# A change to a kernel

A Trainium2 kernel in raw Bass. Each change is traced through the code before it is run; then its result is given, and at the end why.

## The inputs

From the reference program:

~~~python
D_MODEL = 1024
BATCH = 1
SEQ = 256
DEPTH = 2
DEC_BATCH = 8
DEC_SEQ = 1
PAST_LEN = 2048
PAGE_SIZE = 128
N_META = 16
NH_M = 4
DH_M = 128
W_M = NH_M * DH_M
MLSTM_CHUNK = 128
C_CONV = 512
CONV_W = 31
H_A = 8
KV_A = 2
DH_A = 64
ROT_DIM = DH_A // 4
ROPE_THETA = 500000.0
WINDOW = 128
ATTN_BLOCK = WINDOW
D_FF = 2816
FFN_CONV_W = 3
IN_SIZES = (W_M, W_M, W_M, NH_M, NH_M, W_M, C_CONV, C_CONV, H_A * DH_A, KV_A * DH_A, KV_A * DH_A, 3 * D_MODEL)
IN_COLS = sum(IN_SIZES)
RMS_EPS = 1e-6
LN_EPS = 1e-5
kernel_name = "hybrid_mlstm_conformer_swa_step"
_drawn_inputs = setup_inputs
def setup_inputs(seed: int = 0) -> dict:
    key = jax.random.key(seed)
    ks = list(jax.random.split(key, 40))
    def nrm(shape, scale):
        return scale * jax.random.normal(ks.pop(), shape, jnp.float32)
    wb = min(WINDOW, PAST_LEN)
    d = {}
    d['x_prompt'] = nrm((BATCH, SEQ, D_MODEL), 1.0)
    d['x_sample'] = nrm((DEC_BATCH, DEC_SEQ, D_MODEL), 1.0)
    d['state_mlstm_c'] = nrm((DEPTH, DEC_BATCH, NH_M, DH_M, DH_M), 0.05)
    d['state_mlstm_n'] = nrm((DEPTH, DEC_BATCH, NH_M, DH_M), 0.1)
    d['state_mlstm_m'] = nrm((DEPTH, DEC_BATCH, NH_M), 1.0)
    d['state_conv'] = nrm((DEPTH, DEC_BATCH, CONV_W - 1, C_CONV), 0.5)
    d['cache_swa_k'] = nrm((DEPTH, DEC_BATCH, wb, KV_A, DH_A), 1.0)
    d['cache_swa_v'] = nrm((DEPTH, DEC_BATCH, wb, KV_A, DH_A), 1.0)
    d['state_ffn_conv'] = nrm((DEPTH, DEC_BATCH, FFN_CONV_W - 1, D_FF), 1.0)
    d['meta_tokens'] = nrm((N_META, D_MODEL), 1.0)
    d['norm1_g'] = 1.0 + nrm((DEPTH, D_MODEL), 0.02)
    d['w_in'] = nrm((DEPTH, D_MODEL, IN_COLS), D_MODEL ** -0.5)
    d['b_igate'] = nrm((DEPTH, NH_M), 0.1)
    d['b_fgate'] = 3.0 + nrm((DEPTH, NH_M), 0.5)
    d['w_mlstm_out'] = nrm((DEPTH, W_M, D_MODEL), W_M ** -0.5)
    d['w_dconv'] = nrm((DEPTH, CONV_W, C_CONV), CONV_W ** -0.5)
    d['b_dconv'] = nrm((DEPTH, C_CONV), 0.02)
    d['ln_conv_g'] = 1.0 + nrm((DEPTH, C_CONV), 0.02)
    d['ln_conv_b'] = nrm((DEPTH, C_CONV), 0.02)
    d['w_conv_out'] = nrm((DEPTH, C_CONV, D_MODEL), C_CONV ** -0.5)
    d['attn_sinks'] = nrm((DEPTH, H_A), 0.5)
    d['w_attn_out'] = nrm((DEPTH, H_A * DH_A, D_MODEL), (H_A * DH_A) ** -0.5)
    d['b_merge'] = nrm((DEPTH, 3 * D_MODEL), 0.02)
    d['w_out'] = nrm((DEPTH, D_MODEL, D_MODEL), D_MODEL ** -0.5)
    d['norm2_g'] = 1.0 + nrm((DEPTH, D_MODEL), 0.02)
    d['w_ffn_gate'] = nrm((DEPTH, D_MODEL, D_FF), D_MODEL ** -0.5)
    d['w_ffn_up'] = nrm((DEPTH, D_MODEL, D_FF), D_MODEL ** -0.5)
    d['w_ffn_conv'] = nrm((DEPTH, FFN_CONV_W, D_FF), FFN_CONV_W ** -0.5)
    d['b_ffn_conv'] = nrm((DEPTH, D_FF), 0.02)
    d['w_ffn_down'] = nrm((DEPTH, D_FF, D_MODEL), D_FF ** -0.5)
    d['final_norm_g'] = 1.0 + nrm((D_MODEL,), 0.02)
    return d
def setup_inputs(seed=0):
    import zlib
    import numpy as np
    out = dict(_drawn_inputs(seed))
    spreads = {}
    factors = {'attn_sinks': 5.553, 'b_merge': 3.838, 'final_norm_g': 2.797}
    for name, (base, spread) in spreads.items():
        noise = np.random.default_rng([zlib.crc32(name.encode()), seed]).standard_normal(out[name].shape)
        drawn = base * np.exp(spread * noise) if base else spread * noise
        out[name] = __import__('jax').numpy.asarray(drawn.astype(out[name].dtype))
    for name, factor in factors.items():
        out[name] = (out[name] * factor).astype(out[name].dtype)
    return out
~~~

## The kernel

This version passes the check below. Parts that the changes do not touch are left out, as marked.

~~~python
from contextlib import ExitStack
import numpy as np
import concourse.bass as bass
from concourse import mybir
F32 = mybir.dt.float32
F32R = mybir.dt.float32r
ALU = mybir.AluOpType
ACT = mybir.ActivationFunctionType
AX = mybir.AxisListType
P = 128
D_MODEL = 1024
SEQ = 256
DEPTH = 2
NS = 8
PAST_LEN = 2048
N_META = 16
# ... lines 17 to 26 left out
ROT_DIM = DH_A // 4
# ... lines 28 to 30 left out
FFN_CONV_W = 3
RMS_EPS = 1e-6
LN_EPS = 1e-5
NP = N_META + SEQ
T = NP + NS
KD = D_MODEL // P
KC = C_CONV // P
KF = D_FF // P
BLOCKS = [(0, 128), (128, 128), (256, 16)]
# ... lines 40 to 70 left out
def constants():
# ... lines 72 to 77 left out
    half = ROT_DIM // 2
# ... lines 79 to 139 left out
PIECES = weight_pieces()
N_PIECES = len(PIECES)
# ... lines 142 to 146 left out
STEP = {(p[0], p[1]): n for n, p in reversed(list(enumerate(PIECES)))}
KEPT_FROM = N_META - (FFN_CONV_W - 1)
# ... lines 149 to 159 left out
ACT_NO, DVE_NO = {}, {}
# ... lines 161 to 167 left out
SQ_STEPS = 2 * KD - 2
# ... lines 169 to 185 left out
BANK, BEFORE = {}, {}
_last = {}
for _k in TILES:
    _t = TILE_NO[_k]
    BANK[_k] = _t % 3 if _t < WIDE_FROM else (_t - WIDE_FROM + 3) % 6
    BEFORE[_k] = _last.get(BANK[_k])
    _last[BANK[_k]] = _k
GATES_1, GATES_2 = 34, ML_AT[-1]
OPENED = [t for t in range(3 * KD) if GATES_1 < STEP["g", t] < ML_AT[0]]
UNOPENED = [(16, 20), (12, 16), (0, 8)]
assert sorted(OPENED + [t for a, b in UNOPENED for t in range(a, b)]) == list(range(3 * KD))
def splits_first(n):
    if n >= STEP["gate", 0]:
# ... lines 199 to 203 left out
for _n, _p in enumerate(PIECES):
    _old = SPLIT_THROUGH[_n - SLOTS] if _n >= SLOTS else 0
    SPLIT_THROUGH.append(_old + 1)
# ... lines 207 to 212 stand in the diff
     b_igate, b_fgate, w_mlstm_out, w_dconv, b_dconv, ln_g, ln_b, w_conv_out, attn_sinks, w_attn_out, b_merge,
     w_out, norm2_g, w_ffn_gate, w_ffn_up, w_ffn_conv, b_ffn_conv, w_ffn_down, final_g, consts) = ins
    (y_prompt, y_sample, p_c, p_n, p_m, p_conv, p_k, p_v, p_ffn, s_c, s_n, s_m, s_conv, s_k, s_v, s_ffn) = outs
    with ExitStack() as ctx:
# ... lines 217 to 233 left out
        small = sb("small", [P, 128])
        mask_r = sb("mask_r", [P, P + SOURCE_COLS], F32R)
        ones_r = sb("ones_r", [P, P], F32R)
        zone = {}
# ... lines 238 to 240 left out
        def at(name, shape, offset_floats, dt=F32):
            size = int(np.prod(shape[1:]))
            assert offset_floats + size <= arena_floats, (name, offset_floats, size)
            zone[name] = (offset_floats, offset_floats + size)
            return nc.alloc_sbuf_tensor_at(name, shape, dt, offset=arena_at + 4 * offset_floats)
        TK = KC * T
        gates = at("gates", [P, 24, T], 0)
        h_full = at("h_full", [P, KD, T], KD * T)
        rms = at("rms", [P, T], 16 * T)
        rms_inv = at("rms_inv", [P, T], 17 * T)
# ... lines 251 to 286 left out
        zb_end = o
# ... lines 288 to 292 left out
        squares = at("squares", [P, 2, T], zb + 2 * T)
# ... lines 294 to 303 left out
        assert o <= zb_end
        zc = zb_end
# ... lines 306 to 317 left out
        ml_lo = at("ml_lo", [P, NH_M, T], o, F32R)
        lf_row = at("lf_row", [4, T], o)
        b_row = at("b_row", [4, NP], o + T)
# ... lines 321 to 327 stand in the diff
        dw_b = at("dw_b", [P, NH_M, 2 * NS], o); o += 2 * NH_M * NS
        c_prompt = at("c_prompt", [P, NH_M, P], o); o += W_M
        assert o <= zone["cache_k_rows"][0]
        vd = [at(f"vd{i}", [STACK, NS, P], zone[z][0], F32R) for i, z in enumerate(("cache_v_rows", "ml_lo"))]
        n_rows = at("n_rows", [36, P], zone["km_rows"][0])
        conv_std = at("conv_std", [P, 2, T], zone["km_rows"][0] + P)
        o = zone["o_sig"][0]
# ... lines 335 to 340 left out
        gate_buf = at("gate_buf", [P, 4, T], zone["o_sig"][0])
        last_gates = at("last_gates", [P, 10, KF], zone["ml_hi"][0])
        gate_raw = at("gate_raw", [P, 2, T], zone["ml_hi"][0] + 480)
        ffn_rms = at("ffn_rms", [P, T], zone["ml_lo"][0])
        ffn_rms_inv = at("ffn_rms_inv", [P, T], zone["ml_lo"][0] + T)
        xg_hi = at("xg_hi", [P, KD, T], zone["km_t"][0], F32R)
# ... lines 347 to 352 stand in the diff
        unit_small = [small[:, 80 + 16 * i:96 + 16 * i] for i in range(2)]
        samp_small = small[0:64, 112:120]
# ... lines 355 to 360 stand in the diff
        def vcol(name, i=0, n=1):
            a = VEC_AT[name][0] + i
            return vec[:, a:a + n]
        counts = {}
        def sem(name, per_layer, before=0):
            s = ctx.enter_context(nc.semaphore(name))
            counts[name] = (per_layer, before)
            return s
        def value(name, l, k):
            per_layer, before = counts[name]
            return l * per_layer + before + k
# ... lines 372 to 374 left out
        raw_in = [sem(f"raw_in{i}", RAW_THROUGH[N_PIECES - SLOTS + i]) for i in range(SLOTS)]
# ... lines 376 to 382 left out
        c_in = [sem(f"c_in{i}", 32) for i in range(2)]
        cm_in = sem("cm_in", 16 * 9)
        shifted = sem("shifted", 64)
# ... lines 386 to 392 stand in the diff
        x_turned = sem("x_turned", 0, KD)
        squares_summed = sem("squares_summed", 4, 2)
        conv_turned = sem("conv_turned", 3)
# ... lines 396 to 413 left out
        num_done = sem("num_done", 4)
        dots_done = sem("dots_done", 4)
        m_spread = sem("m_spread", 1)
# ... lines 417 to 423 stand in the diff
        rms_ready = sem("rms_ready", 2)
        h_hi_ready = sem("h_hi_ready", 2 * KD)
        vec_ready = sem("vec_ready", 3)
# ... lines 427 to 455 left out
        gate_first = sem("gate_first", KF)
        last_gate_kept = sem("last_gate_kept", KF)
# ... lines 458 to 464 stand in the diff
        h_ready = sem("h_ready", KD)
        h_lo_ready = sem("h_lo_ready", 2 * KD)
# ... lines 467 to 500 left out
        w_split = [sem(f"w_split{i}", SPLIT_THROUGH[N_PIECES - SLOTS + i]) for i in range(SLOTS)]
# ... lines 502 to 511 left out
        ident, ones = con("ident"), con("ones")
# ... lines 513 to 547 left out
        def _(sp):
            sp.dma_start(const[:, 0:2 * P], consts[:, 0:2 * P]).then_inc(const_in, 16)
            sp.dma_start(x_rows[0:N_META, 0, :], meta).then_inc(x_in, 16)
            sp.dma_start(x_rows[N_META:P, 0, :], x_prompt[0, 0:P - N_META, :]).then_inc(x_in, 16)
            sp.dma_start(x_rows[:, 1, :], x_prompt[0, P - N_META:2 * P - N_META, :]).then_inc(x_in, 16)
            sp.dma_start(x_rows[0:N_META, 2, :], x_prompt[0, SEQ - N_META:SEQ, :]).then_inc(x_in, 16)
            sp.dma_start(x_rows[N_META:N_META + NS, 2, :], x_sample[:, 0, :]).then_inc(x_in, 16)
            for l in range(DEPTH):
# ... lines 556 to 616 left out
                def lay_out_cm():
                    sp.wait_ge(cm_rest, value("cm_rest", l, 3))
                    with nc.allow_non_contiguous_dma(reason="a few rows"):
                        for blk, ns, t0, nt, c in SOURCES:
                            for part in range(3):
                                sp.dma_start(cm_rows[part:P:32, c:c + nt].bitcast(F32), cm_parts[:, part, t0:NP].bitcast(F32)).then_inc(cm_in, 16)
# ... lines 623 to 634 left out
                def store_ffn():
                    sp.wait_ge(gate_rows_ready, value("gate_rows_ready", l, 1))
                    sp.dma_start(p_ffn[l, 0].rearrange("w (c p) -> (w c) p", p=P), gate_rows[0:2 * KF, 0, :]).then_inc(stored, 16)
                    for b in range(NS):
                        half, r = divmod((b + 2) * KF, 5 * KF)
                        sp.dma_start(s_ffn[l, b, 1, :].rearrange("(c p) -> c p", p=P),
                                     gate_rows[r:r + KF, half, :]).then_inc(stored, 16)
# ... lines 642 to 647 left out
                other = {0: [load_norm], 3: [load_vectors], 6: [load_states], 14: [store_conv], 24: [store_kv], 28: [store_m],
# ... lines 649 to 652 left out
                         90: [shift_windows], 132: [store_ffn], N_PIECES - 2: [stores_done]}
                for n in range(N_PIECES):
                    for move in other.get(n, ()):
                        move()
                    used = RUNS_THROUGH[n - SLOTS] if n >= SLOTS else RUNS_THROUGH[n - SLOTS + N_PIECES] - N_RUNS
                    sp.wait_ge(runs_done, value("runs_done", l, used))
# ... lines 659 to 671 stand in the diff
            pe.wait_ge(const_in, 16)
            pe.wait_ge(x_in, 16 * 5)
            for c in range(KD):
                if c >= 4:
                    pe.wait_ge(took_dve, c - 3)
                turn(work[c % 4][:, 0:P], x_rows[:, 0, c * P:(c + 1) * P], ident)
                turn(work[c % 4][:, P:2 * P], x_rows[:, 1, c * P:(c + 1) * P], ident)
                turn(work[c % 4][:, 2 * P:T], x_rows[0:T - 2 * P, 2, c * P:(c + 1) * P], ident[0:T - 2 * P, 0:T - 2 * P])\
                    .then_inc(x_turned, 1)
            def sum_squares(i, f, ready):
                pe.wait_ge(squared, ready)
                mm(work[0][:, f:T], ones[:, 0:P], squares[:, 1 - i, f:T], start=(i == 0), stop=(i == 1), skip_group_check=True)\
                    .then_inc(squares_summed, 1)
            pe.wait_ge(took_dve, 5)
            for c in range(KD):
                pe.wait_ge(x_squared, c + 1)
# ... lines 688 to 693 stand in the diff
                    mm(work[1][:, 0:KD], vec_raw[0:KD, 0, :], ident[0:KD, 0:KD], start=True, stop=True).then_inc(vec_turned, 1)
                def turn_vectors():
                    pe.wait_ge(vec_in, value("vec_in", l, 16 * VEC_DMAS))
# ... lines 697 to 699 left out
                    for i, rows in enumerate(VEC_ROWS):
                        n = sum(w for _, w in rows)
                        m = turn(work[1][:, c0:c0 + n], vec_raw[0:n, i, :], ident[0:n, 0:n])
                        c0 += n
                    m.then_inc(vec_turned, 1)
                    for i, n in enumerate((P, P, NS * 2 * KF - 2 * P)):
                        m = turn(work[2][:, i * P:i * P + n], ffn_raw[0:n, i, :], ident[0:n, 0:n])
                    m.then_inc(vec_turned, 1)
                def sum_norm(norm):
                    sum_squares(0, first_token(l, "out"), value("squared", l, SQ_STEPS * norm + SQ_STEPS - 1))
                    sum_squares(1, first_token(l, "out"), value("squared", l, SQ_STEPS * norm + SQ_STEPS))
                def project(pieces):
                    runs = []
                    for n in pieces:
# ... lines 714 to 717 left out
                        for j, tile in enumerate(tiles):
                            run = next(i for i, x in enumerate(RUNS) if x == (n,) + tile)
                            bank = tile_banks[BANK[tile]]
# ... lines 721 to 724 left out
                            if opens and old is not None:
                                if old in ACT_NO:
                                    pe.wait_ge(took_act, value("took_act", l, ACT_NO[old] + 1))
                                else:
                                    pe.wait_ge(took_dve, value("took_dve", l, DVE_NO[old] + 1))
                            cols = slice(0, 8) if kind == "if" else slice(j * P, (j + 1) * P)
# ... lines 731 to 740 left out
                def products(n, out, hi, lo, ks, opens, closes, first_use):
# ... lines 742 to 745 left out
                    for k in ks:
# ... lines 747 to 762 left out
                        first, last = opens and k == 0, closes and k == nk - 1
# ... lines 764 to 774 left out
                def turn_new_conv():
                    pe.wait_ge(took_dve, value("took_dve", l, DVE_NO["glua", KC - 1] + 1))
# ... lines 777 to 788 left out
                def rotate():
# ... lines 790 to 792 left out
                    for i, bank in enumerate((0, 3, 4, 1, 2)):
# ... lines 794 to 796 left out
                        mm(work[bank][:, 0:T], con("rot"), src, start=True, stop=True).then_inc(rotated, 1)
                def move_f():
                    pe.wait_ge(took_dve, value("took_dve", l, DVE_NO["if", 0] + 1))
                    pe.wait_ge(rope_sin, value("rope_sin", l, 1))
                    mm(work[0][0:64, 0:T], con("sel_f", 8), if_rows[:, :], start=True, stop=True).then_inc(f_moved, 1)
                def turn_kv():
# ... lines 803 to 807 left out
                    turn(work[3][0:NS, 3 * P:4 * P], va_t[:, NP:T], ident).then_inc(kv_turned, 1)
# ... lines 809 to 822 left out
                def turn_sample_scores():
                    pe.wait_ge(s_keys_ready, value("s_keys_ready", l, 1))
                    mm(work[2][0:64, 0:P], s_keys[:, :], ident, start=True, stop=True).then_inc(s_turned, 1)
                def turn_sample_probs():
                    pe.wait_ge(s_self, value("s_self", l, 1))
                    mm(work[1][:, P:P + 64], s_rows[:, 0:P], ident[0:64, 0:64], start=True, stop=True)
                    mm(work[1][:, P + 64:P + 96], con("half", 64), p_self[:, :], start=True, stop=True).then_inc(s_turned, 1)
# ... lines 830 to 879 left out
                def turn_ml(i):
                    t0, n = BLOCKS[i]
# ... lines 882 to 915 left out
                def outer(i):
                    h, half = divmod(i, 2)
# ... lines 918 to 922 left out
                    mm(work[3][:, 0:512], dk_stack[:, h * P:(h + 1) * P],
                       vd[h % 2][:, 4 * half:4 * half + 4, :].rearrange("p b v -> p (b v)"), start=True, stop=True).then_inc(outer_done, 1)
# ... lines 925 to 955 left out
                def nums_prompt(h):
# ... lines 957 to 969 left out
                    for blk, ns, t0, nt, c in SOURCES:
                        m = mm(work[2][:, NP:NP + P + 1], k[blk], v_one[blk], start=(blk == 0), stop=(blk == 2),
                               skip_group_check=True)
# ... lines 973 to 981 left out
                def sum_conv():
                    pe.wait_ge(ml_p_ready, value("ml_p_ready", l, 8))
                    pe.wait_ge(conv_added, value("conv_added", l, 3))
                    mm(work[0][:, 0:T], ones[:, 0:P], conv_total[:, 0, :], start=True, stop=True).then_inc(ln_summed, 1)
                def sum_conv_squares():
                    pe.wait_ge(conv_added, value("conv_added", l, 6))
                    pe.wait_ge(centred, value("centred", l, 4))
                    mm(work[0][:, 0:T], ones[:, 0:P], conv_total[:, 1, :], start=True, stop=True).then_inc(ln_summed, 1)
                def spread_m():
                    pe.wait_ge(ml_p_ready, value("ml_p_ready", l, 8))
                    pe.wait_ge(dw_ready, value("dw_ready", l, 3))
                    mm(work[1][:, 0:T], con("sel32", 4), if_rows[0:4, :], start=True, stop=True).then_inc(m_spread, 1)
                def turn_n():
                    pe.wait_ge(n_kept, value("n_kept", l, 4))
                    pe.wait_ge(c_new, value("c_new", l, 8))
                    mm(work[3][0:36, 0:P], n_all, ident, start=True, stop=True).then_inc(n_turned, 1)
                def spread_inverse():
# ... lines 999 to 1003 left out
                    for h in range(NH_M):
                        mm(work[h][:, 0:T], ones[32 * h:32 * h + 1, 0:P], km_t[32 * h:32 * h + 1, 2, :], start=True, stop=True)\
                            .then_inc(inv_spread, 1)
                def turn_gates():
                    pe.wait_ge(last_gate_kept, value("last_gate_kept", l, KF))
                    for half in range(2):
                        m = turn(work[1][0:110, half * P:(half + 1) * P],
                                 last_gates[:, 5 * half:5 * half + 5, :].rearrange("p t c -> p (t c)"), ident)
                    m.then_inc(gates_turned, 1)
                turn_norm()
                for n in range(N_PIECES):
                    if n in SCORES_AT[1:]:
                        pe.wait_ge(masked, value("masked", l, MASKS_THROUGH[SCORES_AT.index(n) - 1]))
                    if n in GROUPS:
# ... lines 1018 to 1025 stand in the diff
                        turn_conv_history()
                    if n == 8:
                        turn_new_conv()
# ... lines 1029 to 1071 left out
                        turn_n()
                        pick_nums()
                    if n == 58:
# ... lines 1075 to 1090 stand in the diff
            return w_raw[n % SLOTS][:, s], w_hi[n % SLOTS][:, s], w_lo[n % SLOTS][:, s]
        def tile_ready(eng, l, tile):
            eng.wait_ge(runs_done, value("runs_done", l, LAST_RUN[tile] + 1))
        @block.scalar
        def _(act):
            go = nc.scalar.activation
            def root_mean(w_sum, n, eps, src, dst, signal):
                act.wait_ge(*w_sum)
# ... lines 1099 to 1104 stand in the diff
            for c in range(KD):
                act.wait_ge(took_dve, c + 1)
                go(x_squares[:, c, :], x[:, c, :], ACT.Square).then_inc(x_squared, 1)
            act.dma_start(const[:, 2 * P:CONST_COLS], consts[:, 2 * P:CONST_COLS]).then_inc(tables_in, 16)
            for l in range(DEPTH):
# ... lines 1110 to 1113 left out
                def first_norm():
                    root_mean((squares_summed, value("squares_summed", l, 0)), D_MODEL, RMS_EPS, work[0][:, 0:T], rms[:, :], rms_ready)
# ... lines 1116 to 1118 left out
                    for c in range(KD):
                        act.wait_ge(h_ready, value("h_ready", l, c + 1))
                        go(h_hi[:, c, :], h_full[:, c, :], ACT.Copy).then_inc(h_hi_ready, 1)
                def second_norm_hi(c):
                    f = first_token(l, "out")
                    act.wait_ge(took_dve, value("took_dve", l, DVE_NO["out", c] + 1))
                    go(xg_hi[:, c, f:T], x[:, c, f:T], ACT.Copy, scale=vcol("norm2", c)).then_inc(h_hi_ready, 1)
                def take(tile):
                    kind, t = tile
                    f = first_token(l, kind)
                    if kind == "gate":
                        act.wait_ge(took_dve, value("took_dve", l, DVE_NO[tile] + 1))
# ... lines 1131 to 1133 left out
                        go(gate_buf[:, t % 4, f:T], gate_raw[:, t % 2, f:T], ACT.Identity, bias=vcol("b_ffn", t),
                           scale=vcol("w_ffn", 2 * KF + t)).then_inc(gate_first, 1)
# ... lines 1136 to 1153 left out
                def open_gates(view, last):
                    act.wait_ge(took_act, value("took_act", l, ACT_NO[last] + 1))
# ... lines 1156 to 1164 left out
                def take_history():
                    for half in range(2):
                        act.wait_ge(conv_turned, value("conv_turned", l, half + 1))
# ... lines 1168 to 1173 left out
                def take_keys():
                    for half in range(2):
                        act.wait_ge(keys_turned, value("keys_turned", l, half + 1))
                        go(key_t[:, 4 * half:4 * half + 4, :].rearrange("p b k -> p (b k)"), work[1 + half][:, :], ACT.Copy)\
                            .then_inc(keys_ready, 1)
                def take_kv():
# ... lines 1180 to 1184 left out
                    go(va_rows[0:N_META, 2, :], work[4][0:N_META, 2 * P:3 * P], ACT.Copy).then_inc(kv_ready, 1)
                def log_forget():
# ... lines 1187 to 1189 left out
                    go(lf_row[:, :], lf_row[:, :], ACT.Exp, scale=-1.0).then_inc(log_step, 1)
                    act.wait_ge(log_step, value("log_step", l, 2))
                    go(lf_row[:, :], lf_row[:, :], ACT.Ln, bias=1.0).then_inc(log_step, 1)
                    load_table(ACT.Exp, 118)
                def weights_ml():
                    act.wait_ge(row_step, value("row_step", l, 10))
                    go(cdw_row[:, NP:NP + 2 * NS], cdw_row[:, NP:NP + 2 * NS], ACT.Exp).then_inc(dw_ready, 1)
                    go(wt_row[:, :], a_row[:, :], ACT.Exp, bias=cm_last).then_inc(dw_ready, 1)
                    go(if_rows[0:4, :], m_row[:, :], ACT.Exp, scale=-1.0).then_inc(dw_ready, 1)
# ... lines 1199 to 1205 left out
                def exp_sample():
# ... lines 1207 to 1209 left out
                    go(samp_small[:, 3:4], sink_s, ACT.Exp, bias=samp_small[:, 1:2]).then_inc(s_exp, 1)
# ... lines 1211 to 1216 left out
                def exp_unit(u):
# ... lines 1218 to 1222 left out
                    for j in range(R_A):
                        s = scores[0:nq, u % 2, j * nk:(j + 1) * nk]
                        go(s, s, ACT.Exp, bias=sm[0:nq, 4 + j:5 + j], accum_out=sm[0:nq, 8 + j:9 + j]).then_inc(unit_exp, 1)
# ... lines 1226 to 1273 left out
                def silu_conv():
                    for c in range(KC):
                        act.wait_ge(ln_inv, value("ln_inv", l, c + 2))
                        go(uc[:, c, :], uc[:, c, :], ACT.Silu, bias=vcol("ln_b", c)).then_inc(conv_silu, 1)
# ... lines 1278 to 1302 left out
                def silus(n):
                    for kind, t in PIECES[n][4]:
                        f = first_token(l, kind)
                        act.wait_ge(gate_conv, value("gate_conv", l, 4 * t + 4))
                        go(gate_buf[:, t % 4, f:T], gate_buf[:, t % 4, f:T], ACT.Silu).then_inc(gate_silu, 1)
                def act_his(n):
                    for kind, t in PIECES[n][4]:
                        f = first_token(l, kind)
                        act.wait_ge(took_dve, value("took_dve", l, DVE_NO["up", t] + 1))
                        go(act_hi[:, t, f:T], gate_buf[:, t % 4, f:T], ACT.Copy).then_inc(act_hi_ready, 1)
                def take_gate_rows():
                    act.wait_ge(gates_turned, value("gates_turned", l, 1))
                    go(gate_rows[:, :, :].rearrange("p i c -> p (i c)"), work[1][0:110, 0:2 * P], ACT.Copy).then_inc(gate_rows_ready, 1)
# ... lines 1316 to 1320 left out
                for n in range(N_PIECES):
# ... lines 1322 to 1344 left out
                    if n == 10:
                        take_keys()
                        if l == 0:
                            act.wait_ge(tables_in, 16)
                            go(ones_r[:, :], ones[:, 0:P], ACT.Copy).then_inc(masks_ready, 1)
                            for blk, ns, t0, nt, c in SOURCES:
                                w = min(nt, P)
                                go(mask_r[:, P + c:P + c + w], con("pmask")[:, 0:w], ACT.Copy).then_inc(masks_ready, 1)
                                if nt > w:
                                    go(mask_r[:, P + c + w:P + c + nt], ones[:, 0:nt - w], ACT.Copy, scale=0.0).then_inc(masks_ready, 1)
# ... lines 1355 to 1414 left out
                    if kind == "gate":
                        silus(n)
                    if kind == "up":
# ... lines 1418 to 1431 stand in the diff
            for i in range(SLOTS):
                pool.memset(small[:, 120 + i:121 + i], 0.0).then_inc(runs_done, 1)
            for i in range(2):
                pool.memset(small[:, 126 + i:127 + i], 0.0).then_inc(vec_turned, 1)
            pool.memset(vm_rows[:, :, :, P:P + 1], 1.0).then_inc(ones_set, 1)
            for l in range(DEPTH):
# ... lines 1438 to 1456 left out
                def pad_samples():
# ... lines 1458 to 1461 left out
                    tt(v_pad[:, :, :, 0:NS], vm_t[:, :, NP:T].unsqueeze(2).to_broadcast([P, NH_M, 3, NS]),
                       ones[:, 0:96].rearrange("p (h r b) -> p h r b", h=NH_M, r=3), ALU.mult).then_inc(v_padded, 1)
                def spread_queries():
# ... lines 1465 to 1468 left out
                    tt(q_diag[:, 0:NH_M * NS * NS].rearrange("p (h c) -> p h c", h=NH_M)[:, :, 0:NS * NS:NS + 1], qm_t[:, :, NP:T],
                       ones[:, 0:NH_M * NS].rearrange("p (h b) -> p h b", h=NH_M), ALU.mult).then_inc(q_diagonal, 1)
# ... lines 1471 to 1494 left out
        def _(dve):
            tt, ts, stt = nc.vector.tensor_tensor, nc.vector.tensor_scalar, nc.vector.scalar_tensor_tensor
            dve.wait_ge(const_in, 16)
            for c in range(KD):
                dve.wait_ge(x_turned, c + 1)
                dve.tensor_copy(x[:, c, :], work[c % 4][:, 0:T]).then_inc(took_dve, 1)
            def square(c, l, k):
# ... lines 1502 to 1504 left out
                if c == 0:
                    dve.wait_ge(squares_summed, value("squares_summed", l, 2 * k - 2))
                elif c >= 2:
                    dve.wait_ge(squared, value("squared", l, done + 2 * c - 1))
                tt(dst, x[:, c, f:T], x[:, c, f:T], ALU.mult).then_inc(squared, 1)
                if 0 < c < KD - 1:
                    dve.wait_ge(squared, value("squared", l, done + 2 * c))
                    tt(squares[:, 1, f:T], squares[:, 1, f:T], squares[:, 0, f:T], ALU.add).then_inc(squared, 1)
            def inverse_root(w, root, inverse, f):
                dve.wait_ge(rms_ready, w)
                dve.reciprocal(inverse[:, f:T], root[:, f:T]).then_inc(rms_inv_ready, 1)
            for l in range(DEPTH):
# ... lines 1517 to 1520 left out
                def first_norm():
                    inverse_root(value("rms_ready", l, 1), rms, rms_inv, 0)
                    split_lo(2)
                    dve.wait_ge(rms_inv_ready, value("rms_inv_ready", l, 1))
                    dve.wait_ge(vec_ready, value("vec_ready", l, 1))
                    def lo(c):
                        dve.wait_ge(h_hi_ready, value("h_hi_ready", l, c + 1))
                        tt(h_lo[:, c, :], h_full[:, c, :], h_hi[:, c, :].bitcast(F32), ALU.subtract).then_inc(h_lo_ready, 1)
                    for c in range(KD):
                        stt(h_full[:, c, :], x[:, c, :], vcol("norm1", c), rms_inv[:, :], ALU.mult, ALU.mult).then_inc(h_ready, 1)
# ... lines 1531 to 1533 left out
                def second_norm_lo(c):
# ... lines 1535 to 1539 left out
                    stt(xg_lo[:, c, f:T], x[:, c, f:T], vcol("norm2", c), xg_hi[:, c, f:T].bitcast(F32), ALU.mult, ALU.subtract).then_inc(h_lo_ready, 1)
                def take(tile):
# ... lines 1542 to 1544 left out
                    bank = tile_banks[BANK[tile]]
# ... lines 1546 to 1560 left out
                    elif kind in ("yb", "ya"):
# ... lines 1562 to 1567 left out
                        else:
                            dve.wait_ge(took_dve, value("took_dve", l, DVE_NO["yc", KD - 1] + 1))
                        o = tt(prod[:, t % 2, f:T], src, gates[:, (KD if kind == "yb" else 0) + t, f:T], ALU.mult)
                    elif kind in ("out", "down"):
                        if kind == "down":
                            tt(gate_buf[:, t % 2, f:T], src, ffn_rms_inv[:, f:T], ALU.mult).then_inc(down_scaled, 1)
                            dve.wait_ge(down_scaled, value("down_scaled", l, t + 1))
                            src = gate_buf[:, t % 2, f:T]
                        tt(x[:, t, f:T], x[:, t, f:T], src, ALU.add).then_inc(took_dve, 1)
                        dve.wait_ge(took_dve, value("took_dve", l, DVE_NO[tile] + 1))
# ... lines 1578 to 1602 left out
                        dve.wait_ge(took_dve, value("took_dve", l, DVE_NO[tile] + 1))
# ... lines 1604 to 1750 left out
                def lay_out_dw():
                    dve.wait_ge(dw_ready, value("dw_ready", l, 1))
                    tt(dw_diag[:, :, :], cdw_row[:, NP:NP + 2 * NS].unsqueeze(1).to_broadcast([4, NH_M, 2 * NS]),
                       ident[0:4, 0:4].unsqueeze(2).to_broadcast([4, NH_M, 2 * NS]), ALU.mult).then_inc(dw_diag_ready, 1)
                def take_a_wt():
                    dve.wait_ge(dw_spread, value("dw_spread", l, 1))
                    dve.tensor_copy(small[:, 56:72], work[4][:, 0:16]).then_inc(a_wt_ready, 1)
                    dve.tensor_copy(small[0:N_META, 72:80], work[4][0:N_META, 16:24]).then_inc(a_wt_ready, 1)
# ... lines 1759 to 1778 left out
                def sample_lows():
                    for k, (stack, bank, rows) in enumerate(((dk_stack, 2, slice(64, 72)), (v_stack, 3, slice(32, 40)))):
                        dve.wait_ge(sk_rows_ready, value("sk_rows_ready", l, k + 1))
                        tt(stack[rows, :], work[bank][rows, :], stack[rows, :].bitcast(F32), ALU.subtract).then_inc(sk_lo_ready, 1)
# ... lines 1783 to 1787 left out
                def add_outer(i):
                    h, half = divmod(i, 2)
# ... lines 1790 to 1795 left out
                def centre():
                    dve.wait_ge(ln_summed, value("ln_summed", l, 1))
                    for c in range(KC):
                        stt(uc[:, c, :], work[0][:, 0:T], -1.0 / C_CONV, uc[:, c, :], ALU.mult, ALU.add).then_inc(centred, 1)
                def norm_conv():
                    inv = conv_std[:, 1, :]
                    dve.wait_ge(ln_std, value("ln_std", l, 1))
                    dve.reciprocal(inv, conv_std[:, 0, :]).then_inc(ln_inv, 1)
                    dve.wait_ge(ln_inv, value("ln_inv", l, 1))
                    for c in range(KC):
                        stt(uc[:, c, :], uc[:, c, :], vcol("ln_g", c), inv, ALU.mult, ALU.mult).then_inc(ln_inv, 1)
# ... lines 1807 to 1810 left out
                def invert_dots():
# ... lines 1812 to 1815 left out
                    dve.reciprocal(km_t[:, 2, :], km_t[:, 2, :]).then_inc(dots_inv, 1)
# ... lines 1817 to 1830 left out
                def act_los(n):
                    for kind, t in PIECES[n][4]:
                        f = first_token(l, kind)
                        dve.wait_ge(act_hi_ready, value("act_hi_ready", l, t + 1))
                        tt(act_lo[:, t, f:T], gate_buf[:, t % 4, f:T], act_hi[:, t, f:T].bitcast(F32), ALU.subtract).then_inc(act_lo_ready, 1)
# ... lines 1836 to 1840 left out
                for n in range(N_PIECES):
# ... lines 1842 to 1844 left out
                    if n == STEP["gate", 0]:
                        second_norm_lo(KD - 1)
                        inverse_root(value("rms_ready", l, 2), ffn_rms, ffn_rms_inv, first_token(l, "out"))
                        dve.wait_ge(rms_inv_ready, value("rms_inv_ready", l, 2))
# ... lines 1849 to 1899 left out
                        divide_nums()
                    if kind == "ya":
                        merged_los(n)
# ... lines 1903 to 1912 stand in the diff
          "w_out", "norm2_g", "w_ffn_gate", "w_ffn_up", "w_ffn_conv", "b_ffn_conv", "w_ffn_down", "final_norm_g"]
OUTPUTS = [(1, SEQ, D_MODEL), (NS, 1, D_MODEL)] + [
    shape for b, prompt in ((1, True), (NS, False)) for shape in (
        (DEPTH, b, NH_M, DH_M, DH_M), (DEPTH, b, NH_M, DH_M), (DEPTH, b, NH_M), (DEPTH, b, HIST, C_CONV),
        (DEPTH, b, WINDOW, KV_A, DH_A), (DEPTH, b, WINDOW, KV_A, DH_A), (DEPTH, b, FFN_CONV_W - 1, D_FF))]
def kernel(**inputs):
# ... lines 1919 to 1927 left out
    for i, shape in enumerate(OUTPUTS):
# ... lines 1929 to 1932 left out
~~~

## The check

Each version is built for the chip and then run in the instruction-level simulator with its race detector on. The run must end, and the outputs must be finite and agree with the reference within bounds. A version can fail by a data race, a semaphore race, a deadlock, NaN or inf, wrong values, a read of memory that it has not written, or a refusal by the build. The simulator fills memory that was never written with NaN and refuses most reads of bytes that still belong to an earlier tile.

## Change 1, to the kernel above

~~~diff
--- before.py
+++ after.py
@@ -207,6 +207,8 @@
 MASKS_THROUGH = [2, 4, 6, 8, 10, 12]
 PT_THROUGH = [1, 2, 4, 6, 8, 10]
 STORES = 2 + 1 + 2 + 1 + NS
+Y_TURNED = {STEP["down", t + 1] + 1: t for t in range(KD - 1)}
+Y_SPLIT = D_MODEL // 2
 Y_BLOCKS = [(N_META, P), (N_META + P, P), (NP, NS)]
 def program(nc, ins, outs):
     (x_prompt, x_sample, state_c, state_n, state_m, state_conv, cache_k, cache_v, state_ffn, meta, norm1_g, w_in,
@@ -321,7 +323,8 @@
         a_row = at("a_row", [4, NP], o + T + NP)
         wt_row = at("wt_row", [4, NP], o + T + 2 * NP); o += TK
         vm_rows = at("vm_rows", [P, 3, NH_M, P + 1], o); o += 3 * NH_M * (P + 1)
-        y_rows = at("y_rows", [P, 3, D_MODEL], 18 * T)
+        y_rows = at("y_rows", [P, 3, D_MODEL], zone["c_head0"][0])
+        assert zone["y_rows"][1] <= zb_end
         o = zb + 2 * W_M
         o += NH_M * NS
         qn_t = at("qn_t", [P, NH_M, NS], o); o += NH_M * NS
@@ -347,6 +350,7 @@
         xg_lo = at("xg_lo", [P, KD, T], zone["c_head0"][0], F32R)
         gate_rows = at("gate_rows", [110, 2, P], zone["ml_hi"][0] + 224)
         sink_b, sink_s, bias_if = small[:, 0:8], small[0:64, 8:9], small[0:8, 9:10]
+        y_roots, y_invs = small[:, 20:23], small[:, 23:26]
         m_old, cm_last = small[0:4, 10:18], small[0:4, 18:19]
         n_all = small[:, 20:56]
         a_wt = small[:, 56:80].rearrange("p (b c) -> p b c", b=3)
@@ -355,6 +359,7 @@
         ps_tile = [ctx.enter_context(nc.psum_tensor(f"ps_tile{i}", [P, 512], F32)) for i in range(3)]
         work = [ctx.enter_context(nc.psum_tensor(f"work{i}", [P, 512], F32)) for i in range(5)]
         tile_banks = ps_tile + work[2:5]
+        sum_banks = [work[0], tile_banks[BANK["down", KD - 3]], tile_banks[BANK["down", KD - 4]]]
         def con(name, rows=P):
             a, b = CONST_AT[name]
             return const[0:rows, a:b]
@@ -386,7 +391,7 @@
         conv_stored = sem("conv_stored", 32)
         kv_stored = sem("kv_stored", 64)
         stored = sem("stored", 16 * STORES)
-        y_stored = sem("y_stored", 0, 64)
+        y_stored = sem("y_stored", 0, 16 * 5)
         c_stored = [sem(f"c_stored{i}", 32) for i in range(2)]
         runs_done = sem("runs_done", N_RUNS, SLOTS)
         vec_turned = sem("vec_turned", 3, 2)
@@ -417,7 +422,7 @@
         n_turned = sem("n_turned", 1)
         inv_spread = sem("inv_spread", 4)
         gates_turned = sem("gates_turned", 1)
-        y_turned = sem("y_turned", 0, 6)
+        y_turned = sem("y_turned", 0, KD)
         took_act = sem("took_act", len(ACT_NO))
         x_squared = sem("x_squared", 0, KD)
         w_hi_ready = sem("w_hi_ready", N_PIECES)
@@ -458,7 +463,12 @@
         gate_silu = sem("gate_silu", KF)
         act_hi_ready = sem("act_hi_ready", KF)
         gate_rows_ready = sem("gate_rows_ready", 1)
-        y_rows_half = sem("y_rows_half", 0, 6)
+        y_gained = sem("y_gained", 0, KD)
+        y_kept = sem("y_kept", 0, 2 * (KD - 1))
+        y_rooted = sem("y_rooted", 0, 3)
+        y_inverted = sem("y_inverted", 0, 2)
+        y_act_rows = sem("y_act_rows", 0, 3)
+        y_dve_rows = sem("y_dve_rows", 0, 5)
         took_dve = sem("took_dve", len(DVE_NO), KD)
         squared = sem("squared", 2 * SQ_STEPS)
         rms_inv_ready = sem("rms_inv_ready", 2)
@@ -659,13 +669,18 @@
                     for dst, src in weight_source(l, n):
                         sp.dma_start(dst, src).then_inc(raw_in[n % SLOTS], 16)
             sp.wait_ge(shifted, value("shifted", DEPTH, 0))
-            for half in range(2):
-                cols = slice(half * 512, (half + 1) * 512)
-                sp.wait_ge(y_rows_half, 3 * half + 2)
-                sp.dma_start(y_prompt[0, :, cols].rearrange("(i p) d -> p i d", p=P), y_rows[:, 0:2, cols]).then_inc(y_stored, 16)
-                sp.wait_ge(y_rows_half, 3 * half + 3)
-                sp.dma_start(y_sample[:, 0, cols], y_rows[0:NS, 2, cols]).then_inc(y_stored, 16)
-            sp.wait_ge(y_stored, 64)
+            left, right = slice(0, Y_SPLIT), slice(Y_SPLIT, D_MODEL)
+            sp.wait_ge(y_dve_rows, 1)
+            sp.dma_start(y_prompt[0, 0:P, left], y_rows[:, 0, left]).then_inc(y_stored, 16)
+            sp.wait_ge(y_act_rows, 1)
+            sp.dma_start(y_prompt[0, P:2 * P, left], y_rows[:, 1, left]).then_inc(y_stored, 16)
+            sp.wait_ge(y_dve_rows, 3)
+            sp.dma_start(y_prompt[0, 0:P, right], y_rows[:, 0, right]).then_inc(y_stored, 16)
+            sp.wait_ge(y_act_rows, 3)
+            sp.dma_start(y_prompt[0, P:2 * P, right], y_rows[:, 1, right]).then_inc(y_stored, 16)
+            sp.wait_ge(y_dve_rows, 5)
+            sp.dma_start(y_sample[:, 0, :], y_rows[0:NS, 2, :]).then_inc(y_stored, 16)
+            sp.wait_ge(y_stored, 16 * 5)
         @block.tensor
         def _(pe):
             mm, turn = nc.tensor.matmul, nc.tensor.transpose
@@ -688,6 +703,22 @@
                 m = mm(work[0][:, 0:T], ones[:, 0:P], x_squares[:, c, :], start=(c == 0), stop=(c == KD - 1))
                 if c >= KD - 2:
                     m.then_inc(squares_summed, 1)
+            def turn_y(t):
+                pe.wait_ge(y_gained, t + 1)
+                if t == 0:
+                    pe.wait_ge(gate_rows_ready, value("gate_rows_ready", DEPTH - 1, 1))
+                else:
+                    pe.wait_ge(y_kept, 2 * t)
+                for i, (t0, n) in enumerate(Y_BLOCKS):
+                    bank = tile_banks[BANK["down", KD - 2]] if (t, i) == (KD - 1, 1) else work[1]
+                    m = turn(bank[0:n, i * P:(i + 1) * P], gate_buf[:, 2 + t % 2, t0:t0 + n], ident)
+                m.then_inc(y_turned, 1)
+            def sum_rows(i):
+                pe.wait_ge(squared, value("squared", DEPTH - 1, 2 * SQ_STEPS - 1 + i))
+                for j, (t0, n) in enumerate(Y_BLOCKS):
+                    m = mm(sum_banks[j][0:n, 0:1], squares[:, 1 - i, t0:t0 + n], ones[:, 0:1], start=(i == 0), stop=(i == 1),
+                           skip_group_check=True)
+                m.then_inc(squares_summed, 1)
             for l in range(DEPTH):
                 def turn_norm():
                     pe.wait_ge(norm_in, value("norm_in", l, 16))
@@ -1018,8 +1049,10 @@
                         project([n, n + 1, n + 2])
                     elif n - 1 not in GROUPS and n - 2 not in GROUPS:
                         project([n])
-                    if n == N_PIECES - 1:
+                    if n == N_PIECES - 1 and l < DEPTH - 1:
                         sum_norm(1)
+                    if l == DEPTH - 1 and n in Y_TURNED:
+                        turn_y(Y_TURNED[n])
                     if n == 3:
                         turn_vectors()
                     if n == 5:
@@ -1075,16 +1108,9 @@
                         spread_inverse()
                     if n == STEP["down", 1]:
                         turn_gates()
-            for j in range(6):
-                half, i = divmod(j, 3)
-                t0, n = Y_BLOCKS[i]
-                if j >= 4:
-                    pe.wait_ge(y_rows_half, j - 3)
-                for c in range(4):
-                    if i == 0:
-                        pe.wait_ge(h_ready, value("h_ready", DEPTH, 4 * half + c + 1))
-                    m = turn(work[1 + j % 4][0:n, c * P:(c + 1) * P], h_full[:, 4 * half + c, t0:t0 + n], ident)
-                m.then_inc(y_turned, 1)
+            sum_rows(0)
+            sum_rows(1)
+            turn_y(KD - 1)
         def split_views(n, k0, k1):
             ncol = PIECES[n][3]
             s = slice(k0 * ncol, k1 * ncol)
@@ -1099,6 +1125,16 @@
                 go(dst, src, ACT.Sqrt, bias=eps, scale=1.0 / n).then_inc(signal, 1)
             def load_table(function, column):
                 go(small[:, column:column + 1], ones[:, 0:1], function)
+            def gain_y(t):
+                act.wait_ge(took_dve, value("took_dve", DEPTH - 1, DVE_NO["down", t] + 1))
+                if t >= 2:
+                    act.wait_ge(y_turned, t - 1)
+                go(gate_buf[:, 2 + t % 2, N_META:T], x[:, t, N_META:T], ACT.Copy, scale=vcol("final", t)).then_inc(y_gained, 1)
+            def keep_y(t):
+                act.wait_ge(y_turned, t + 1)
+                cols = slice(t * P, (t + 1) * P)
+                go(y_rows[:, 0:2, cols], work[1][:, 0:2 * P].rearrange("p (i c) -> p i c", i=2), ACT.Copy).then_inc(y_kept, 1)
+                go(y_rows[0:NS, 2, cols], work[1][0:NS, 2 * P:3 * P], ACT.Copy).then_inc(y_kept, 1)
             act.wait_ge(const_in, 16)
             load_table(ACT.Sqrt, 118)
             go(mask_r[:, 0:P], ident, ACT.Copy).then_inc(masks_ready, 1)
@@ -1418,14 +1454,23 @@
                         act_his(n)
                     if n == STEP["down", 1]:
                         take_gate_rows()
-            root_mean((squares_summed, value("squares_summed", DEPTH, 0)), D_MODEL, RMS_EPS, work[0][:, KEPT_FROM:T],
-                      rms[:, KEPT_FROM:T], rms_ready)
-            for j in range(6):
-                half, i = divmod(j, 3)
-                n = Y_BLOCKS[i][1]
-                act.wait_ge(y_turned, j + 1)
-                o = go(y_rows[0:n, i, half * 512:(half + 1) * 512], work[1 + j % 4][0:n, :], ACT.Copy)
-                o.then_inc(y_rows_half, 1)
+                    if n == STEP["down", 2] and l == DEPTH - 1:
+                        load_table(ACT.Sqrt, 119)
+                    if l == DEPTH - 1 and n - 1 in Y_TURNED:
+                        keep_y(Y_TURNED[n - 1])
+                    if l == DEPTH - 1 and n + 1 in Y_TURNED:
+                        gain_y(Y_TURNED[n + 1])
+            gain_y(KD - 1)
+            act.wait_ge(squares_summed, value("squares_summed", DEPTH, 0))
+            for j, (t0, n) in enumerate(Y_BLOCKS):
+                go(y_roots[0:n, j:j + 1], sum_banks[j][0:n, 0:1], ACT.Sqrt, bias=RMS_EPS, scale=1.0 / D_MODEL).then_inc(y_rooted, 1)
+            act.wait_ge(y_inverted, 2)
+            act.wait_ge(y_kept, 2 * (KD - 1))
+            last = D_MODEL - P
+            go(y_rows[:, 1, 0:Y_SPLIT], y_rows[:, 1, 0:Y_SPLIT], ACT.Copy, scale=y_invs[:, 1:2]).then_inc(y_act_rows, 1)
+            go(y_rows[:, 1, Y_SPLIT:last], y_rows[:, 1, Y_SPLIT:last], ACT.Copy, scale=y_invs[:, 1:2]).then_inc(y_act_rows, 1)
+            act.wait_ge(y_turned, KD)
+            go(y_rows[:, 1, last:D_MODEL], tile_banks[BANK["down", KD - 2]][:, P:2 * P], ACT.Copy, scale=y_invs[:, 1:2]).then_inc(y_act_rows, 1)
         @block.gpsimd
         def _(pool):
             tt = nc.gpsimd.tensor_tensor
@@ -1903,10 +1948,18 @@
                     if kind == "up":
                         act_los(n)
                     taps(sum(TAPS_AT[:n]), TAPS_AT[n])
-            inverse_root(value("rms_ready", DEPTH, 1), rms, rms_inv, KEPT_FROM)
-            dve.wait_ge(rms_inv_ready, value("rms_inv_ready", DEPTH, 1))
-            for c in range(KD):
-                stt(h_full[:, c, KEPT_FROM:T], x[:, c, KEPT_FROM:T], vcol("final", c), rms_inv[:, KEPT_FROM:T], ALU.mult, ALU.mult).then_inc(h_ready, 1)
+            last = D_MODEL - P
+            dve.wait_ge(y_rooted, 3)
+            dve.reciprocal(y_invs[:, 0:2], y_roots[:, 0:2]).then_inc(y_inverted, 1)
+            dve.reciprocal(y_invs[0:NS, 2:3], y_roots[0:NS, 2:3]).then_inc(y_inverted, 1)
+            dve.wait_ge(y_inverted, 2)
+            dve.wait_ge(y_kept, 2 * (KD - 1))
+            ts(y_rows[:, 0, 0:Y_SPLIT], y_rows[:, 0, 0:Y_SPLIT], y_invs[:, 0:1], None, ALU.mult).then_inc(y_dve_rows, 1)
+            ts(y_rows[:, 0, Y_SPLIT:last], y_rows[:, 0, Y_SPLIT:last], y_invs[:, 0:1], None, ALU.mult).then_inc(y_dve_rows, 1)
+            dve.wait_ge(y_turned, KD)
+            ts(y_rows[:, 0, last:D_MODEL], work[1][:, 0:P], y_invs[:, 0:1], None, ALU.mult).then_inc(y_dve_rows, 1)
+            ts(y_rows[0:NS, 2, 0:last], y_rows[0:NS, 2, 0:last], y_invs[0:NS, 2:3], None, ALU.mult).then_inc(y_dve_rows, 1)
+            ts(y_rows[0:NS, 2, last:D_MODEL], work[1][0:NS, 2 * P:3 * P], y_invs[0:NS, 2:3], None, ALU.mult).then_inc(y_dve_rows, 1)
 INPUTS = ["x_prompt", "x_sample", "state_mlstm_c", "state_mlstm_n", "state_mlstm_m", "state_conv", "cache_swa_k",
           "cache_swa_v", "state_ffn_conv", "meta_tokens", "norm1_g", "w_in", "b_igate", "b_fgate", "w_mlstm_out",
           "w_dconv", "b_dconv", "ln_conv_g", "ln_conv_b", "w_conv_out", "attn_sinks", "w_attn_out", "b_merge",
~~~

### Trace

**Step 1. The hunks.**
- `Y_TURNED` maps piece `STEP["down", t+1]+1` to t for t = 0..6; `Y_SPLIT` = 512.
- `y_rows` [128, 3, 1024] moves to the start of `c_head0`, with an assert against `zb_end`.
- `y_roots`, `y_invs`: columns 20:23 and 23:26 of `small`, inside `n_all` (20:56).
- `sum_banks`: `work[0]` and the banks of down tiles 5 and 4.
- Semaphores: `y_stored` 80, `y_turned` 8; new `y_gained`, `y_kept`, `y_rooted`, `y_inverted`, `y_act_rows`, `y_dve_rows`; `y_rows_half` goes.
- SP: five stores replace four.
- PE: `turn_y`, `sum_rows`; the last `sum_norm(1)` and the six old transpose groups go.
- ACT: `gain_y`, `keep_y`, a Sqrt table load, three roots, three scalings.
- DVE: two reciprocals and five scalings replace the final norm.

**Step 2. Queue positions.** Write D(t) for `STEP["down", t]`, taken as consecutive; `PIECES` is left out. PE runs `turn_y(t)` at n = D(t+1)+1 = D(t+2), ACT runs `gain_y(t)` at D(t+1) and `keep_y(t)` at D(t+3). With D(7) as the last piece, `turn_y(6)` and `keep_y(5)` would fall at N_PIECES and `keep_y(6)` beyond it, so `y_kept` could never reach 14. This must be tested against a constant: T = 280, K = 2816 is 22 chunks, and `split_views(n, k0, k1)` and `products(..., opens, closes)` show tiles cut over K; `STEP` uses `reversed` to keep the first of several pieces per key. So D(t) is not necessarily consecutive. `keep_y(6)` needs D(7)+2 ≤ N_PIECES−1, three pieces or more per down tile. The deciding lines are left out.

**Step 3. A bound from the printed numbers.** The SP table has `132: [store_ffn]`, which waits on `gate_rows_ready`, raised at D(1) on ACT; `90: [shift_windows]` and `N_PIECES - 2: [stores_done]` bracket it. That gives no piece count per tile. For n in `GROUPS` PE projects `[n, n + 1, n + 2]` together, which gives no piece count per tile either. With three pieces per tile and s = D(t+1): ACT `gain_y(t)` at s, PE `turn_y(t)` at s+1, ACT `keep_y(t)` at s+2. If so, for t = 6 these would be the last three pieces. The trace continues on that reading.

**Step 4. Cycle check.** `gain_y(t)` waits `took_dve` for down t, whose matmuls precede s on PE. `turn_y(t)` waits `y_gained >= t+1` and `y_kept >= 2t`; `keep_y(t-1)` sits at s−1 on ACT and waits `y_turned >= t`, raised at s−2. For t = 0: `gate_rows_ready`; `take_gate_rows` and `gain_y(0)` are both at D(1), and `turn_gates` is at D(1) on PE, before `turn_y(0)` at D(1)+1. Last trip: `gain_y(7)` waits `y_turned >= 6`, already 7. `sum_rows` gives `squares_summed` its two increments in place of `sum_norm(1)`, so `value("squares_summed", 2, 0)` = 10 is reached. No cycle appears. Each new semaphore has one incrementing engine and totals 8, 14, 3, 2, 3, 5, and `y_stored` totals 80, all equal to the largest waits.

**Step 5. `gate_buf` slots 2 and 3.** DVE's down take uses slots `t % 2`, disjoint. `gain_y(t)` rewrites slot 2 + t%2 after `y_turned >= t-1`, which is `turn_y(t-2)` complete. Earlier readers are `act_los` of tiles 18 and 19; down 0 consumes `act_lo`, and `gain_y(0)` follows down 0's take, which closes it. The transposes read columns 16:144, 144:272, 272:280, all within `N_META:T`.

**Step 6. `work[1]` in the loop.** `turn_y(t)` writes columns 0:384 after both copies of `keep_y(t-1)`; `keep_y(t)` reads after `y_turned >= t+1`, attached to the last transpose. The Trainium skill, "TensorE: Matmul & The Clock Gate", states that matmuls complete in program order. `tile_banks` holds `work[2:5]`, not `work[1]`. Ordered.

**Step 7. The move of `y_rows`.** It covers 3072 floats from `c_head0`, where `xg_lo` (8 × 280 floats) lies. PE reads `xg_lo` in gate and up tiles, all before down 0, and `keep_y(0)` follows `turn_y(0)`. The remaining 832 floats cover names that are left out, as do `act_hi`, `act_lo`; the assert holds or fails on unseen sizes. Every block of `y_rows` is written by `keep_y` for columns 0:896 and by the tail for 896:1024 before a store.

**Step 8. `sum_rows`.** It waits `squared` at 27 and 28 of layer 1, the values `sum_norm(1)` used. These come from `square(7)` on DVE, after the takes of down 4 and 5, so those banks are free. Do three groups clash? They use three different banks: consecutive tiles cycle `% 6`, so tiles 4, 5, 6, 7 have four banks, and `work[0]` is outside the cycle. Each group has `start` on i = 0 only. Operands are fp32 `squares` [128, n] and `ones[:, 0:1]`, one output column, fp32 PSUM.

**Step 9. Tail banks.** `turn_y(7)` may run while ACT reads the sums: it writes `work[1]` and the bank of down 6; ACT reads `work[0]` and banks of tiles 5 and 4. Disjoint. Afterwards ACT reads the bank of down 6, DVE reads `work[1]` twice. The Trainium skill, "PSUM — Partial Sum Buffer", warns that even two readers on different engines collide in one bank; here ACT's last `work[1]` read is `keep_y(6)`, and DVE waits `y_kept >= 14`. The down 6 bank was last read by DVE before `took_dve` for tile 7, which `gain_y(7)` waits on. Closed.

**Step 10. `small` columns.** `y_roots` overwrite `n_all`, last read by `turn_n` on PE before piece 58; the root waits on PE's later `squares_summed`. Column 2 is written on rows 0:8 and read on rows 0:8 only. Both engines wait `y_inverted >= 2` before using the scalars. `load_table(ACT.Sqrt, 119)` writes column 119, inside `samp_small` (112:120), whose columns 1 and 3 are shown in use in attention, far upstream through PE's later tiles; whether another load writes 119 unordered is left out.

**Step 11. Scalings and stores.** ACT's in-place scalings wait on its own `y_kept >= 14`, and touch block 1; DVE touches blocks 0 and 2, disjoint ranges per instruction. Left halves wait count 1; right halves wait 3, covering 512:896 and 896:1024; the sample rows wait 5. The removed waits served only removed work.

**Step 12. Values.** y = x · gain · 1/sqrt(sum/1024 + eps), the same product as before. `vcol("final", t)` is per partition while features lie on partitions; the inverse is per partition after the transpose puts tokens there. Block 1 of chunk 7 lands at columns 128:256 and is read there.

**Step 13. Weighing.** No fault follows from the printed lines. Open points: the piece count per down tile (a deadlock if below three), then unseen tenants of the new `y_rows` range. The riskiest new access is `turn_y` rewriting `work[1]`, closed by `pe.wait_ge(y_kept, 2 * t)`. The forecast is a pass.

Verdict before the run: it passes the check (chance of passing: 66 in 100).

### Result

The version passed the check. It also gave the right result on a Trainium2 chip.

## Why change 1 passed

A near version failed with a data race:

~~~text
PsumBankConflict: PSUM bank conflict (core 0): DVE READ(work1) and the earlier Activation READ(work1) both use PSUM bank 4, partitions 0-31, and nothing orders them: the earlier instruction is Activation instruction #989 and engine DVE is only synchronized with Activation instructions through #986.
Prior Instruction I-11187 : ACT Activation wait:S[y_turned]>=8 out=[dt.float32@y_rows_118_set+1920:[[3072, 128], [1, 128]]] in=[dt.float32@work1_set+128:[[512, 128], [1, 128]], 0, dt.float32@small_set+24:[[128, 128], [1, 1]], 0] func=ActivationFunctionType.Copy  update:S[y_act_rows]++1
[cut]
~~~

From that version to this one (the hunks that bear on the fault; 2 others are left out):

~~~diff
--- before.py
+++ after.py
@@ -360,4 +360,5 @@
         work = [ctx.enter_context(nc.psum_tensor(f"work{i}", [P, 512], F32)) for i in range(5)]
         tile_banks = ps_tile + work[2:5]
+        sum_banks = [work[0], tile_banks[BANK["down", KD - 3]], tile_banks[BANK["down", KD - 4]]]
         def con(name, rows=P):
             a, b = CONST_AT[name]
@@ -710,10 +711,11 @@
                     pe.wait_ge(y_kept, 2 * t)
                 for i, (t0, n) in enumerate(Y_BLOCKS):
-                    m = turn(work[1][0:n, i * P:(i + 1) * P], gate_buf[:, 2 + t % 2, t0:t0 + n], ident)
+                    bank = tile_banks[BANK["down", KD - 2]] if (t, i) == (KD - 1, 1) else work[1]
+                    m = turn(bank[0:n, i * P:(i + 1) * P], gate_buf[:, 2 + t % 2, t0:t0 + n], ident)
                 m.then_inc(y_turned, 1)
             def sum_rows(i):
                 pe.wait_ge(squared, value("squared", DEPTH - 1, 2 * SQ_STEPS - 1 + i))
                 for j, (t0, n) in enumerate(Y_BLOCKS):
-                    m = mm(work[0][0:n, j:j + 1], squares[:, 1 - i, t0:t0 + n], ones[:, 0:1], start=(i == 0), stop=(i == 1),
+                    m = mm(sum_banks[j][0:n, 0:1], squares[:, 1 - i, t0:t0 + n], ones[:, 0:1], start=(i == 0), stop=(i == 1),
                            skip_group_check=True)
                 m.then_inc(squares_summed, 1)
@@ -1461,6 +1463,6 @@
             gain_y(KD - 1)
             act.wait_ge(squares_summed, value("squares_summed", DEPTH, 0))
-            go(y_roots[:, 0:2], work[0][:, 0:2], ACT.Sqrt, bias=RMS_EPS, scale=1.0 / D_MODEL).then_inc(y_rooted, 1)
-            go(y_roots[0:NS, 2:3], work[0][0:NS, 2:3], ACT.Sqrt, bias=RMS_EPS, scale=1.0 / D_MODEL).then_inc(y_rooted, 1)
+            for j, (t0, n) in enumerate(Y_BLOCKS):
+                go(y_roots[0:n, j:j + 1], sum_banks[j][0:n, 0:1], ACT.Sqrt, bias=RMS_EPS, scale=1.0 / D_MODEL).then_inc(y_rooted, 1)
             act.wait_ge(y_inverted, 2)
             act.wait_ge(y_kept, 2 * (KD - 1))
@@ -1469,5 +1471,5 @@
             go(y_rows[:, 1, Y_SPLIT:last], y_rows[:, 1, Y_SPLIT:last], ACT.Copy, scale=y_invs[:, 1:2]).then_inc(y_act_rows, 1)
             act.wait_ge(y_turned, KD)
-            go(y_rows[:, 1, last:D_MODEL], work[1][:, P:2 * P], ACT.Copy, scale=y_invs[:, 1:2]).then_inc(y_act_rows, 1)
+            go(y_rows[:, 1, last:D_MODEL], tile_banks[BANK["down", KD - 2]][:, P:2 * P], ACT.Copy, scale=y_invs[:, 1:2]).then_inc(y_act_rows, 1)
         @block.gpsimd
         def _(pool):
~~~

The easiest place to break is the tail, where ACT and DVE both read the output of `turn_y(KD - 1)` after the same wait, `y_turned >= KD`, with no semaphore between them. The Trainium skill, "PSUM — Partial Sum Buffer", states that two engines in one bank and quadrant collide even when both only read and touch different columns.

The near version put all three blocks in `work[1]`. Its message names I-11187, the ACT Copy with `wait:S[y_turned]>=8` reading `work1_set+128`, which is `work[1][:, P:2 * P]`, and a DVE read of `work1`: one of the two DVE scalings from `work[1]`; the printed part of the message does not say which. DVE was synchronized with ACT only through #986, and the read is #989.

The line that prevents this is `bank = tile_banks[BANK["down", KD - 2]] if (t, i) == (KD - 1, 1) else work[1]`, with ACT's last Copy reading that bank. ACT's last read of `work[1]` is then `keep_y(6)`, covered by `dve.wait_ge(y_kept, 2 * (KD - 1))`.

`sum_banks` closes a second risk from the same skill page: in the near version three interleaved groups each had `start` in `work[0]`, and a later start clears the earlier group's bits. What that did to the values: not run.

The trace in hindsight. The tail-bank step, 9, decided it: it named the reader-against-reader rule and the split of banks. Step 8 is false in one point: only `squared` 28 comes from `square(7)`; 27 is the add in `square(6)`, since `square(0)` and `square(7)` increment once and the six between increment twice. The wait for 27 is the one before the first writes into `sum_banks`, so it is `square(6)` that must follow the takes of down 4 and 5; the calls of `square` are left out, and the pass showed no conflict there.

Steps 2 and 3 rested on left-out lines and guessed three pieces per down tile; the pass settles that `y_kept` reaches 14, not the piece count. Step 7 left the 832 floats past `xg_lo` and the `zb_end` assert to unseen lines, and step 10 left column 119 open; the pass settles all three for the check. Step 8's four distinct banks assumed consecutive tile numbers at or past `WIDE_FROM`, which is not printed; the pass showed no conflict there.

To carry over. When the evacuation of one PE result is split between ScalarE and VectorE behind the same semaphore, check that the two engines read different PSUM banks or quadrants, or that one waits on the other; disjoint columns of one bank are not enough.
